# A change to a kernel

A Trainium2 kernel in Tile. Each change is traced through the code before it is run; then its result is given, and at the end why.

## The inputs

From the reference program:

~~~python
D_MODEL = 1024
BATCH = 1
SEQ = 1024
DEPTH = 1
MIX_WIDTH = D_MODEL
RET_HEADS = 4
RET_DK = MIX_WIDTH // (2 * RET_HEADS)
RET_DV = MIX_WIDTH // (2 * RET_HEADS)
RET_WIDTH = RET_HEADS * RET_DV
RET_CHUNK = 128
DIFF_HEADS = 4
DIFF_DQK = MIX_WIDTH // (4 * DIFF_HEADS)
DIFF_DV = 2 * DIFF_DQK
DIFF_WIDTH = DIFF_HEADS * DIFF_DV
Q_BLOCK = 128
IN_SPLITS = [RET_HEADS * RET_DK, RET_HEADS * RET_DK, RET_WIDTH, RET_WIDTH,
             DIFF_HEADS * 2 * DIFF_DQK, DIFF_HEADS * 2 * DIFF_DQK, DIFF_WIDTH]
IN_COLS = sum(IN_SPLITS)
IN_OFFSETS = [int(o) for o in np.cumsum(IN_SPLITS)[:-1]]
PEER_HEADS = 8
PEER_TOPK = 16
N_KEYS = 128
N_EXPERTS = N_KEYS * N_KEYS
PEER_DQ = 256
PEER_TOKEN_BLOCK = 128
RMS_EPS = 1e-6
NEG_INF = -1e30
kernel_name = "hybrid_retnet_diffattn_peer"
_drawn_inputs = setup_inputs
def setup_inputs(seed: int = 0) -> dict:
    key = jax.random.key(seed)
    ks = jax.random.split(key, 13)
    f = jnp.float32
    x = jax.random.normal(ks[0], (BATCH, SEQ, D_MODEL), f)
    norm_mix_g = 1.0 + 0.02 * jax.random.normal(ks[1], (DEPTH, D_MODEL), f)
    w_in = jax.random.normal(ks[2], (DEPTH, D_MODEL, IN_COLS), f) * D_MODEL ** -0.5
    diff_lambda = 0.1 * jax.random.normal(ks[3], (DEPTH, 4, DIFF_DQK), f)
    diff_subln_g = 1.0 + 0.02 * jax.random.normal(ks[4], (DEPTH, DIFF_DV), f)
    w_out = jax.random.normal(ks[5], (DEPTH, MIX_WIDTH, D_MODEL), f) * MIX_WIDTH ** -0.5
    norm_ffn_g = 1.0 + 0.02 * jax.random.normal(ks[6], (DEPTH, D_MODEL), f)
    peer_wq = jax.random.normal(ks[7], (DEPTH, D_MODEL, PEER_HEADS * PEER_DQ), f) * D_MODEL ** -0.5
    peer_subkeys = jax.random.normal(ks[8], (DEPTH, PEER_HEADS, 2, N_KEYS, PEER_DQ // 2), f) * (PEER_DQ // 2) ** -0.5
    peer_u = jax.random.normal(ks[9], (DEPTH, N_EXPERTS, D_MODEL), f) * D_MODEL ** -0.5
    peer_v = jax.random.normal(ks[10], (DEPTH, N_EXPERTS, D_MODEL), f) * PEER_TOPK ** -0.5
    final_norm_g = 1.0 + 0.02 * jax.random.normal(ks[11], (D_MODEL,), f)
    return {"x": x, "norm_mix_g": norm_mix_g, "w_in": w_in, "diff_lambda": diff_lambda,
            "diff_subln_g": diff_subln_g, "w_out": w_out, "norm_ffn_g": norm_ffn_g,
            "peer_wq": peer_wq, "peer_subkeys": peer_subkeys, "peer_u": peer_u,
            "peer_v": peer_v, "final_norm_g": final_norm_g}
def setup_inputs(seed=0):
    import zlib
    import numpy as np
    out = dict(_drawn_inputs(seed))
    spreads = {}
    factors = {'diff_lambda': 7.069, 'diff_subln_g': 4.006, 'norm_ffn_g': 9.808, 'final_norm_g': 8.041}
    for name, (base, spread) in spreads.items():
        noise = np.random.default_rng([zlib.crc32(name.encode()), seed]).standard_normal(out[name].shape)
        drawn = base * np.exp(spread * noise) if base else spread * noise
        out[name] = __import__('jax').numpy.asarray(drawn.astype(out[name].dtype))
    for name, factor in factors.items():
        out[name] = (out[name] * factor).astype(out[name].dtype)
    return out
~~~

## The kernel

This version passes the check below. Parts that the changes do not touch are left out, as marked.

~~~python
import math
from contextlib import ExitStack
from itertools import chain, islice
from types import SimpleNamespace
import numpy as np
import concourse.bass as bass
import concourse.tile as tile
from concourse import mybir
from concourse._compat import with_exitstack
from concourse.masks import make_identity
F32 = mybir.dt.float32
F32R = mybir.dt.float32r
F16 = mybir.dt.float16
BF = mybir.dt.bfloat16
I32 = mybir.dt.int32
U32 = mybir.dt.uint32
AF = mybir.ActivationFunctionType
ALU = mybir.AluOpType
AX = mybir.AxisListType
P = 128
T = 1024
D = 1024
NT = T // P
DC = D // P
H = 4
PH = 8
K = 16
HK = PH * K
NK = 128
EPS = 1e-6
NEG = -1e30
LOW = -3.4e38
GS = 2.0 ** 15
GROUPS = [(0, 3, False), (3, 5, True)]
DT = [t for g0, nt, d in GROUPS if d for t in range(g0, g0 + nt)]
ST = [t for g0, nt, d in GROUPS if not d for t in range(g0, g0 + nt)]
ND, NS = len(DT), len(ST)
TB = ND * P
GC = 32
NGC = TB // GC
GPAD = 128
EG = 4
KEEP = 4
RAW = 4
UG = 4
SPILL = 44
PACE = (2, 1)
SLOW = 4
PER = 2
NC2 = 80
TC = {"schedule_with_timeline_sim": True}
def shape_constants():
    lg = np.log1p(-np.exp2(-5.0 - np.arange(H)))
    j = np.arange(P)
    it = np.where(j[None, None, :] >= j[None, :, None],
                  np.exp(-lg[:, None, None] * (j[None, :, None] + 1.0)), 0.0)
    c = {
        "intra": it.transpose(1, 0, 2).reshape(P, H * P),
        "cross": np.exp(lg[None, :] * (j[:, None] + 1.0)),
        "kdec": np.exp(lg[None, :] * (P - 1.0 - j[:, None])),
        "mask": np.where(j[None, :] > j[:, None], NEG, 0.0),
        "iok": np.broadcast_to(np.arange(K)[None, :], (P, K)),
        "iop": np.broadcast_to(np.repeat(np.arange(NK), 2)[None, :], (P, 2 * NK)),
    }
    off, parts, at = {}, [], 0
    for n, a in c.items():
        off[n] = (at, at + a.shape[1])
        at += a.shape[1]
        parts.append(a)
    big = np.concatenate(parts, axis=1).astype(np.float32)
    slopes = np.exp2(-8.0 * (np.arange(H) + 1.0) / H)
    al = np.zeros((3, H * P + T), np.float32)
    rel = np.arange(T) - (T - P)
    for h in range(H):
        al[0, h * P:(h + 1) * P] = -slopes[h] * j
        al[1:, h * P:(h + 1) * P] = slopes[h]
    al[0, H * P:] = 1.0
    al[1, H * P:] = 128.0 * np.floor(rel / 128.0)
    al[2, H * P:] = rel - 128.0 * np.floor(rel / 128.0)
    return big, off, al, [float(np.exp(g * P)) for g in lg]
BIG, OFF, ALB, CDEC = shape_constants()
@with_exitstack
def layer_kernel(ctx, tc, x, wt, wn, wo, wq, sk, ut, u, v, gmix, gffn, gfin, gsub, dlam, consts, alb, out):
    nc = tc.nc
    V, A, PE, G, SY = nc.vector, nc.scalar, nc.tensor, nc.gpsimd, nc.sync
# ... lines 86 to 89 left out
    dv_d = tc.dram_tile([NT, P, H * P], F32, name="dv_d")
    g_d = tc.dram_tile([NGC, P, NK * GC + GPAD], F32, name="g_d")
    cp = ctx.enter_context(tc.tile_pool(name="cp", bufs=1))
    ident = cp.tile([P, P], F32, name="ident")
    make_identity(nc, ident)
    identb = cp.tile([P, P], BF, name="identb")
    V.tensor_copy(identb, ident)
    iop = cp.tile([P, NK, 2], F16, name="iop")
    iok = cp.tile([P, K], F16, name="iok")
    one = cp.tile([P, 1, 1], U32, name="one")
    V.memset(one, 1)
    eps = cp.tile([P, 1], F32, name="eps")
    V.memset(eps, EPS)
    idxA = [cp.tile([P, HK], I32, name=f"idx{t}") for t in range(NS)]
    gA = [cp.tile([P, HK], F32, name=f"gA{t}") for t in range(NS)]
    S = cp.tile([P, H, P], F32, name="S")
    def rstd(pool, ms, n, name):
        r = pool.tile(list(ms.shape), F32, tag="rs_" + name, name="rs_" + name, bufs=2)
        A.activation(r, ms, AF.Sqrt, bias=eps, scale=1.0 / n)
        V.reciprocal(r, r)
        return r
    def front(m, pp, cst, g0, nt, dense, late):
        n = nt * P
        first, last = g0 == 0, g0 + nt == NT
        halves = [(0, n)] if n <= 512 else [(0, n // 2), (n // 2, n)]
        def bankA(name):
            return pp.tile([P, 2, 512], F32, tag="A", bufs=2, name=name)
        def bankB(name):
            return pp.tile([P, 512], F32, tag="B", bufs=2, name=name)
        def bankT(name):
            return pp.tile([P, 512], F32, tag="T", bufs=2, name=name)
        def big(shape, name, dt=F32):
            return m.tp.tile(shape, dt, tag="big", bufs=m.nbig, name=name)
        def chunk(src, shape):
            raw = wp.tile(shape, F32, tag="raw", bufs=RAW, name="wraw")
            SY.dma_start(raw, src)
            hi = wp.tile(shape, F32R, tag="uh", bufs=2, name="whi")
            A.activation(hi, raw, AF.Copy)
            lo = wp.tile(shape, F32R, tag="ul", bufs=2, name="wlo")
            V.tensor_sub(lo, raw, hi.bitcast(F32))
            return hi, lo
        def mm(ps, a, b, start, stop):
            PE.matmul(ps, a[0], b[0], start=start, stop=False)
            PE.matmul(ps, a[0], b[1], start=False, stop=False)
            PE.matmul(ps, a[1], b[0], start=False, stop=stop)
        def at(ops, *ix):
            return [o[ix] for o in ops]
        def proj_t(src, xs):
            w = chunk(src, [P, DC, P])
            res = []
            for a, b in halves:
                ps = bankT("psT")[:, :b - a]
                for dc in range(DC):
                    mm(ps, at(w, slice(None), dc), at(xs, slice(None), dc, slice(a, b)), dc == 0, dc == DC - 1)
                res.append((a, b, ps))
            return res
        def proj_n(srcs, xs, done):
            ps = []
            while len(ps) < nt:
                if nt - len(ps) == 1 and dense:
                    ps.append(bankT("psN1"))
                else:
                    two = bankA("psN2")
                    ps += [two[:, 0], two[:, 1]]
            for c, src in enumerate(srcs):
                w = chunk(src, [P, 2, 512])
                for t in range(nt):
                    for k in range(2):
                        dc = 2 * c + k
                        mm(ps[t], at(xs, slice(None), dc, slice(t * P, (t + 1) * P)), at(w, slice(None), k),
                           dc == 0, dc == DC - 1)
                if c < len(srcs) - 1:
                    yield
            for t in range(nt):
                done(t, ps[t])
            yield
        def split_t(src_of, name):
            th = m.hp.tile([P, DC, n], F32R, tag="hTh", name=name + "h")
            tl = m.hp.tile([P, DC, n], F32R, tag="hTl", name=name + "l")
            for t in range(nt):
                src = src_of(t)
                srcs = src if isinstance(src, tuple) else (src[:, :512], src[:, 512:])
                for q in range(2):
                    ps = bankB("psX").rearrange("p (c t) -> p c t", c=4)
                    for c in range(4):
                        PE.transpose(ps[:, c], srcs[q][:, c * P:(c + 1) * P], ident)
                    dst = th[:, 4 * q:4 * q + 4, t * P:(t + 1) * P]
                    A.activation(dst, ps, AF.Copy)
                    V.tensor_sub(tl[:, 4 * q:4 * q + 4, t * P:(t + 1) * P], ps, dst.bitcast(F32))
                yield
            return th, tl
        gm = big([P, D], "gmix")
        SY.dma_start(gm, gmix.to_broadcast([P, D]))
        def normed(t):
            ms = m.tp.tile([P, 1], F32, tag="ms", bufs=2, name="ms")
            xt = big([P, D], "xt")
            SY.dma_start(xt, x[g0 + t])
            jk = big([P, D], "jk", BF)
            A.activation(jk, xt, AF.Square, accum_out=ms)
            r = rstd(m.tp, ms, D, "x")
            V.scalar_tensor_tensor(xt, xt, r, gm, op0=ALU.mult, op1=ALU.mult)
            return xt
        hx = yield from split_t(normed, "h")
        rv = m.vp.tile([P, nt, 512], F32, tag="rv", name="rv")
        def put_dv(t, ps):
            dvt = big([P, 512], "dvt")
            A.activation(dvt, ps, AF.Copy)
            SY.dma_start(dv_d[g0 + t], dvt)
        yield from proj_n([wn[c] for c in range(4)], hx, lambda t, ps: A.activation(rv[:, t], ps, AF.Copy))
        yield from proj_n([wn[8 + c] for c in range(4)], hx, put_dv)
        yield "projected"
        fp = m.fp
        yd = fp.tile([P, nt, 512], F32, tag="yd", name="yd")
        msr = fp.tile([P, nt, H], F32, name="msr")
        msd = fp.tile([P, nt, H], F32, name="msd")
        def retention(h):
            qT = wp.tile([P, n], F32, tag="ga", bufs=2, name="qT")
            for a, b, ps in proj_t(wt[2 * h], hx):
                A.activation(qT[:, a:b], ps, AF.Copy)
            yield
            kT = fp.tile([P, n], F32, tag="kT", bufs=2, name="kT")
            for a, b, ps in proj_t(wt[2 * h + 1], hx):
                A.activation(kT[:, a:b], ps, AF.Copy, scale=P ** -0.5)
            yield
            for t in range(nt):
                tg = g0 + t
                sl = slice(t * P, (t + 1) * P)
                vt = rv[:, t, h * P:(h + 1) * P]
                pa = bankT("pa")
                PE.matmul(pa[:, :P], kT[:, sl], qT[:, sl], start=True, stop=True)
                am = fp.tile([P, P], F32, tag="at", bufs=2, name="am")
                V.tensor_mul(am, pa[:, :P], cst["intra"][:, h])
                if tg < NT - 1:
                    PE.transpose(pa[:, P:2 * P], kT[:, sl], ident)
                    kn = fp.tile([P, P], F32, tag="kn", bufs=2, name="kn")
                    A.activation(kn, pa[:, P:2 * P], AF.Copy, scale=cst["kdec"][:, h:h + 1])
                po = bankT("po")
                PE.matmul(po[:, :P], am, vt, start=True, stop=(tg == 0))
                if tg:
                    PE.matmul(po[:, :P], qT[:, sl], S[:, h], start=False, stop=True)
                if tg < NT - 1:
                    PE.matmul(po[:, P:2 * P], kn, vt, start=True, stop=True)
                    if tg:
                        V.scalar_tensor_tensor(S[:, h], S[:, h], CDEC[h], po[:, P:2 * P], op0=ALU.mult, op1=ALU.add)
                    else:
                        V.tensor_copy(S[:, h], po[:, P:2 * P])
                jk = fp.tile([P, P], BF, tag="jk", bufs=2, name="jk")
                A.activation(jk, po[:, :P], AF.Square, scale=cst["cross"][:, h:h + 1],
                             accum_out=msr[:, t, h:h + 1])
                A.activation(vt, po[:, :P], AF.Copy, scale=cst["cross"][:, h:h + 1])
                yield
        def attention(h):
            L = (g0 + nt) * P
            lo0 = g0 * P
            q2 = [fp.tile([P, n], F32R, tag=f"q2{m}", bufs=1, name=f"q2{m}") for m in range(2)]
            for a, b, ps in proj_t(wt[8 + 2 * h], hx):
                for m in range(2):
                    own, oth = slice(64 * m, 64 * m + 64), slice(64 - 64 * m, 128 - 64 * m)
                    A.activation(q2[m][own, a:b], ps[own], AF.Copy, scale=0.125)
                    V.scalar_tensor_tensor(q2[m][oth, a:b], ps[own], 0.125, q2[m][own, a:b].bitcast(F32),
                                           op0=ALU.mult, op1=ALU.subtract)
            yield
            kd2 = fp.tile([P, 2, L], F32R, tag="R", name="kd")
            kd = [kd2[:, m] for m in range(2)]
            kl = fp.tile([P, L], F32R, tag="kl", name="kl")
            if not first:
                for m, tl in enumerate(kd + [kl]):
                    G.dma_start(tl[:, :lo0], kd_d[h, m][:, :lo0])
            dvh = fp.tile([P, g0 + nt, P], F32, tag="dvh", bufs=1, name="dvh")
            SY.dma_start(dvh, dv_d[:g0 + nt, :, h * P:(h + 1) * P].rearrange("t p c -> p t c"))
            for a, b, ps in proj_t(wt[8 + 2 * h + 1], hx):
                sl = slice(lo0 + a, lo0 + b)
                for m in range(2):
# ... lines 263 to 266 left out
            if not last:
                for m, tl in enumerate(kd + [kl]):
                    SY.dma_start(kd_d[h, m][:, lo0:L], tl[:, lo0:].bitcast(F32))
            yield
            for t in range(nt):
                tg = g0 + t
                Lq = (tg + 1) * P
                e, Z = [], fp.tile([P, 4], F32, tag="Z", bufs=2, name="Z")
                for m in range(2):
                    pr = slice(m * 64, (m + 1) * 64)
                    ps = bankA("psS")
                    ql = slice(t * P, (t + 1) * P)
                    for b in range((Lq + 511) // 512):
# ... lines 280 to 286 left out
                        if diag:
                            PE.matmul(o[:, c1 - c0 - P:], identb, cst["mask"], start=False, stop=True)
                    flat = ps.rearrange("p a b -> p (a b)")[:, :Lq]
                    V.tensor_reduce(Z[:, 2 + m:3 + m], flat, axis=AX.X, op=ALU.max, negate=True)
                    em = big([P, Lq], f"e{m}")
                    A.activation(em, flat, AF.Exp, bias=Z[:, 2 + m:3 + m], accum_out=Z[:, m:m + 1])
                    e.append(em)
                rz = fp.tile([P, 3], F32, tag="rz", bufs=2, name="rz")
                V.reciprocal(rz[:, :2], Z[:, :2])
                V.tensor_scalar(rz[:, 2:3], rz[:, 1:2], Z[:, 0:1], cst["nlam"], op0=ALU.mult, op1=ALU.mult)
                V.scalar_tensor_tensor(e[0], e[1], rz[:, 2:3], e[0], op0=ALU.mult, op1=ALU.add)
# ... lines 298 to 305 left out
                for b in range(tg + 1):
                    PE.matmul(po[:, :P], aT[:, b], dvh[:, b], start=(b == 0), stop=(b == tg))
                jk = fp.tile([P, P], BF, tag="jk", bufs=2, name="jk")
                A.activation(jk, po[:, :P], AF.Square, scale=rz[:, 0:1], accum_out=msd[:, t, h:h + 1])
                A.activation(yd[:, t, h * P:(h + 1) * P], po[:, :P], AF.Copy, scale=rz[:, 0:1])
                yield
        yield from retention(0)
        for h in range(H):
            yield from weave(attention(h), retention(h + 1) if h < H - 1 else iter(()))
        rg = fp.tile([P, nt, 512], F32, tag="R", name="rg")
# ... lines 316 to 327 left out
        x2 = [p.tile([P, nt, 512], F32, tag=tg, name="x2" + tg) for p, tg in ((m.vp, "rv"), (fp, "R"))]
# ... lines 329 to 335 left out
        def normed2(t):
            ms = fp.tile([P, 2], F32, tag="ms2", bufs=2, name="ms2")
# ... lines 338 to 340 left out
            mt = fp.tile([P, 1], F32, tag="ms", bufs=2, name="mt")
# ... lines 342 to 350 left out
        nx = yield from split_t(normed2, "n")
        late.nx = nx
        yield "routing"
        tv = fp.tile([P, nt, PH, 2, K], F32, tag="yd", name="tv")
        ti = fp.tile([P, nt, PH, 2, K], U32, tag="R", name="ti")
        for hp in range(2 * PH):
            h = hp // 2
            qT = wp.tile([P, n], F32, tag="ga", bufs=2, name="pqT")
            for a, b, ps in proj_t(wq[hp], nx):
                A.activation(qT[:, a:b], ps, AF.Copy)
            skt = fp.tile([P, NK], F32, tag="skt", bufs=1, name="skt")
            SY.dma_start(skt, sk[hp])
            sc = fp.tile([P, nt, NK], F32, tag="kT", bufs=2, name="sc")
# ... lines 364 to 378 left out
            if hp % 2:
                V.tensor_copy(late.tf[:, :nt, h], ti[:, :, h])
                cd = fp.tile([P, nt, NC2], F32, tag="kl", name="cd")
# ... lines 382 to 393 left out
    class Routed:
        def __init__(self, rp, nt, sfx):
            self.tf = rp.tile([P, nt, PH, 2, K], F16, name="tf" + sfx)
            self.cv = rp.tile([P, nt, PH, K], F32, name="cv" + sfx)
            self.ci = rp.tile([P, nt, PH, K], U32, name="ci" + sfx)
    def decode(rp, late, t, eqs=("eq", 1), tmp="tmp"):
        tmps = rp.tile([P, 8, PH, K], U32, tag=tmp, bufs=1, name="tmps")
        row, col, sh, up = (tmps[:, i] for i in range(4))
        shf, ce = tmps[:, 4].bitcast(F32), tmps[:, 5].bitcast(F32)
        V.tensor_single_scalar(row, late.ci[:, t], 4, op=ALU.logical_shift_right)
        V.tensor_single_scalar(col, late.ci[:, t], K - 1, op=ALU.bitwise_and)
        V.tensor_scalar(shf, row, 1.0, -1.0, op0=ALU.max, op1=ALU.mult)
        V.tensor_scalar_add(sh, shf, 5.0)
        V.tensor_tensor(up, col, sh, op=ALU.logical_shift_right)
        V.tensor_tensor(row, one.to_broadcast([P, PH, K]), row, op=ALU.logical_shift_left)
        V.tensor_single_scalar(row, row, 1, op=ALU.logical_shift_right)
        c2 = rp.tile([P, 2, PH * K, 2], F16, tag="c2", bufs=1, name="c2")
        def two(a):
            return a.rearrange("p h k -> p (h k)")[:, :, None].to_broadcast([P, PH * K, 2])
        V.tensor_tensor(c2[:, 0], two(row), two(up), op=ALU.add)
        V.tensor_tensor(up, up, sh, op=ALU.logical_shift_left)
        V.tensor_tensor(c2[:, 1], two(col), two(up), op=ALU.subtract)
        ij = []
        for p in range(2):
            eq = rp.tile([P, PH, K, K], F16, tag=eqs[0], bufs=eqs[1], name="eq")
            V.tensor_tensor(eq.rearrange("p h k (a b) -> p (h k) a b", b=2),
                            iok.rearrange("p (a b) -> p a b", b=2)[:, None].to_broadcast([P, PH * K, K // 2, 2]),
                            c2[:, p, :, None].to_broadcast([P, PH * K, K // 2, 2]), op=ALU.is_equal)
            V.tensor_tensor(eq, eq, late.tf[:, t, :, p, None, :].to_broadcast([P, PH, K, K]), op=ALU.mult)
            w = K // 2
            while w > 1:
                V.tensor_add(eq[:, :, :, :w], eq[:, :, :, :w], eq[:, :, :, w:2 * w])
                w //= 2
            iF = tmps[:, 6 + p].bitcast(F32)
            V.tensor_add(iF, eq[:, :, :, 0], eq[:, :, :, 1])
            ij.append(iF)
        V.tensor_sub(ce, late.cv[:, t], late.cv[:, t, :, 0:1].to_broadcast([P, PH, K]))
        A.activation(ce, ce, AF.Exp)
        zs = rp.tile([P, PH], F32, tag="zs", bufs=1, name="zs")
        V.tensor_reduce(zs, ce, axis=AX.X, op=ALU.add)
        V.reciprocal(zs, zs)
        return ij[0], ij[1], ce, zs[:, :, None].to_broadcast([P, PH, K])
    def sparse_routes(rp, late, g0, nt, *rooms):
        for lt in range(nt):
            t = ST.index(g0 + lt)
            i1, i2, ce, zi = decode(rp, late, lt, *rooms)
            V.tensor_mul(gA[t].rearrange("p (h k) -> p h k", h=PH), ce, zi)
            V.scalar_tensor_tensor(i1, i1, float(NK), i2, op0=ALU.mult, op1=ALU.add)
            V.tensor_copy(idxA[t].rearrange("p (h k) -> p h k", h=PH), i1)
            yield
    def dense_routes(rp, gp, pp, late):
        for t in range(ND):
            i1, i2, ce, zi = decode(rp, late, t)
            V.tensor_mul(ce, ce, zi)
            ps = pp.tile([P, 4, P], F32, tag="B", bufs=2, name="psR")
            for c, src in enumerate((i1, i2, ce)):
                PE.transpose(ps[:, c], src.rearrange("p h k -> p (h k)"), ident)
            r = rp.tile([P, 4, P], F16, tag="rt", bufs=2, name="rt")
            A.activation(r[:, 0:2], ps[:, 0:2], AF.Copy)
            A.activation(r[:, 2], ps[:, 2], AF.Copy, scale=GS)
            V.scalar_tensor_tensor(r[:, 3], ps[:, 2], GS, r[:, 2], op0=ALU.mult, op1=ALU.subtract)
            yield
            yield from build_g(gp, pp, r, t)
    def build_g(gp, pp, r, tb):
        for s in range(P // GC):
            st = gp.tile([P, NK, GC], F32, tag="st", bufs=2, name="st")
            for q in range(GC // 8):
                t0 = s * GC + q * 8
                oh = gp.tile([P, 4, 4, NK, 2], F16, tag="oh", bufs=2, name="oh")
                def tk(c):
                    return r[:, c, t0:t0 + 8].rearrange("p (a b) -> p a b", b=2)[:, :, None].to_broadcast([P, 4, NK, 2])
# ... lines 465 to 469 left out
                for b in range(2):
                    ps = pp.tile([P, 4, P], F32, tag="BT"[b], bufs=2, name="psG")
# ... lines 472 to 480 left out
    def front_consts(fp, wp):
        cst = {}
        def big(shape, name):
            return wp.tile(shape, F32, tag="raw", bufs=RAW, name=name)
        def bcast(nme, src, w):
            t = fp.tile([P, w], F32, name=nme)
            SY.dma_start(t, src.to_broadcast([P, w]))
            cst[nme] = t
        bcast("gsub", gsub, P)
        A.mul(cst["gsub"], cst["gsub"], 0.8)
        def part(nm, keep=False):
            a, b = OFF[nm]
            s = fp.tile([P, b - a], F32, name="c_" + nm) if keep else big([P, b - a], "c_" + nm)
            SY.dma_start(s, big_c[:, a:b])
            return s
# ... lines 496 to 499 left out
        mb = fp.tile([P, P], BF, name="maskb")
        V.tensor_copy(mb, part("mask"))
        cst["mask"] = mb
        ab = fp.tile([3, H * P + T], BF, name="ab")
# ... lines 504 to 511 left out
        lp = big([P, 4, 64], "lp")
# ... lines 513 to 515 left out
        ls = fp.tile([P, 3], F32, name="ls")
# ... lines 517 to 519 left out
        nl = fp.tile([P, 1], F32, name="nlam")
# ... lines 521 to 523 left out
    def pool(name, es=ctx, **kw):
        return es.enter_context(tc.tile_pool(name=name, bufs=1, reuse_waits="tile", **kw))
    def weave(a, b, na=1, nb=1):
        i = j = 0
        while a is not None or b is not None:
            if b is None or (a is not None and i * nb <= j * na):
                i += 1
                try:
                    yield next(a)
                except StopIteration:
                    a = None
            else:
                j += 1
                try:
                    yield next(b)
                except StopIteration:
                    b = None
    def last_dve():
        ins = nc.cur_bb.bb.instructions
        return next(i for i in reversed(ins) if i.engine == V.engine).name
    gates = []
    def gated(g):
        for y in g:
            gates.extend([last_dve()] * PER)
            yield y
    def run(g):
        for _ in g:
            pass
    def until(g, mark):
        for y in g:
            if y == mark:
                return
            yield y
    sp = pool("sp")
    lp = pool("lp")
    wp = pool("wp")
    cst = front_consts(cp, wp)
    HB = TB // 2
    (s0, sn, _), (d0, dn, _) = GROUPS
    late = Routed(lp, dn, "d")
    units = [(t, hf) for t in range(ND) for hf in range(2)]
    def load_u(ei):
        raw = wp.tile([P, DC, P], F32, tag="raw", bufs=RAW, name="uraw")
        SY.dma_start(raw, ut[ei])
        uh = wp.tile([P, DC, P], F32R, tag="uh", bufs=2, name="uh")
        A.activation(uh, raw, AF.Copy)
        ul = wp.tile([P, DC, P], F32R, tag="ul", bufs=2, name="ul")
        V.tensor_sub(ul, raw, uh.bitcast(F32))
        return uh, ul
    def experts_in(ei, bank):
        uh, ul = load_u(ei)
        xh, xl = late.nx
        ga = wp.tile([P, TB], F32, tag="ga", bufs=2, name="ga")
        for hf in range(2):
            sl = slice(hf * HB, (hf + 1) * HB)
            ps = bank(hf)[:, :HB]
            for dc in range(DC):
                PE.matmul(ps, uh[:, dc], xh[:, dc, sl], start=(dc == 0), stop=False)
                PE.matmul(ps, uh[:, dc], xl[:, dc, sl], start=False, stop=False)
                PE.matmul(ps, ul[:, dc], xh[:, dc, sl], start=False, stop=(dc == DC - 1))
            A.activation(ga[:, sl], ps, AF.Gelu)
        return ga
    def spills(pf):
        for ei in range(SPILL):
            two = pf.tile([P, 2, 512], F32, tag="A", bufs=2, name="psHs")
            SY.dma_start(hs_d[ei], experts_in(ei, lambda hf: two[:, hf]))
            yield
    with ExitStack() as es:
        pf = pool("pf", es, space=bass.MemoryType.PSUM)
        ms, md = SimpleNamespace(), SimpleNamespace()
        with ExitStack() as e2:
            fs = pool("fs", e2)
            ms.tp = ms.hp = ms.vp = ms.fp = fs
            ms.nbig = md.nbig = 4
            md.tp, md.hp, md.vp = fs, wp, lp
            lates = Routed(fs, sn, "s")
            gs = front(ms, pf, cst, s0, sn, False, lates)
            gd = front(md, pf, cst, d0, dn, True, late)
            run(until(gs, "routing"))
            run(weave(chain(gs, sparse_routes(fs, lates, s0, sn, ("big", 4), "rv")), until(gd, "projected"), 19, 13))
        with ExitStack() as e2:
            fd = pool("fd", e2)
            md.tp = md.fp = fd
            md.nbig = 4
            run(gated(until(gd, "routing")))
            gh = spills(pf)
            run(weave(gd, islice(gh, 16 // SLOW), SLOW, 1))
        gp = pool("gp", es)
        run(weave(dense_routes(gp, gp, pf, late), gh, *PACE))
        gates.append(last_dve())
    pd = pool("pd", space=bass.MemoryType.PSUM)
    kept = {un: pd.tile([P, 512], F32, name=f"kp{i}") for i, un in enumerate(units[:KEEP])}
    dp = pool("dp")
    gfb = lp.tile([P, D], F32, tag="rv", name="gfb")
    SY.dma_start(gfb, gfin.to_broadcast([P, D]))
    def finish(pl, acc, t, j):
        m = pl.tile([P, 1], F32, tag="fms", bufs=2, name="fms")
        A.activation(j, acc, AF.Square, accum_out=m)
        r = rstd(pl, m, D, "f")
        V.scalar_tensor_tensor(j, acc, r, gfb, op0=ALU.mult, op1=ALU.mult)
        SY.dma_start(out[t], j)
    acc = {}
    for un in units[KEEP:]:
        acc[un] = dp.tile([P, 512], F32, name=f"acc{un[0]}{un[1]}")
        SY.dma_start(acc[un], x2_d[DT[un[0]]][:, 512 * un[1]:512 * (un[1] + 1)])
    NG = NK // EG
    for g in range(NG):
        gt = dp.tile([P, NGC, EG, GC], F32, tag="gt", bufs=1, name="gt")
        SY.dma_start(gt.rearrange("p c e t -> p c (e t)"),
                     g_d[:, :, g * EG * GC:(g + 1) * EG * GC].rearrange("c p x -> p c x"))
        Wh, Wl, Vh, Vl = [], [], [], []
        def vmm(ps, un, e, start, stop):
            sl = slice(un[0] * P, (un[0] + 1) * P)
            so = slice(un[1] * 512, (un[1] + 1) * 512)
            PE.matmul(ps, Wh[e][:, sl], Vh[e][:, so], start=start, stop=False)
            PE.matmul(ps, Wh[e][:, sl], Vl[e][:, so], start=False, stop=False)
            PE.matmul(ps, Wl[e][:, sl], Vh[e][:, so], start=False, stop=stop)
        for e in range(EG):
            ei = g * EG + e
            if ei < SPILL:
                ga = wp.tile([P, TB], F32, tag="ga", bufs=2, name="gl")
                SY.dma_start(ga, hs_d[ei])
            else:
                ga = experts_in(ei, lambda hf: pd.tile([P, 512], F32, tag="H", bufs=2, name="psH"))
            gv = ga.rearrange("p (c t) -> p c t", t=GC)
            V.tensor_mul(gv, gv, gt[:, :, e])
            wh = dp.tile([P, TB], F32R, tag="wh", bufs=EG, name="wh")
            A.activation(wh, ga, AF.Copy)
            wl = dp.tile([P, TB], F32R, tag="wl", bufs=EG, name="wl")
            V.tensor_sub(wl, ga, wh.bitcast(F32))
            vr = wp.tile([P, D], F32, tag="raw", bufs=RAW, name="vraw")
            SY.dma_start(vr, v[ei * P:(ei + 1) * P])
            vh = dp.tile([P, D], F32R, tag="vh", bufs=EG, name="vh")
            A.activation(vh, vr, AF.Copy)
            vl = dp.tile([P, D], F32R, tag="vl", bufs=EG, name="vl")
            V.tensor_sub(vl, vr, vh.bitcast(F32))
            Wh.append(wh), Wl.append(wl), Vh.append(vh), Vl.append(vl)
        for es in (range(EG - 1), (EG - 1,)):
            for un in kept:
                for e in es:
                    vmm(kept[un], un, e, g == 0 and e == 0, g == NG - 1 and e == EG - 1)
        for un in units[KEEP:]:
            ps = pd.tile([P, 512], F32, tag="V", bufs=2, name="psV")
            for e in range(EG):
                vmm(ps, un, e, e == 0, e == EG - 1)
            V.tensor_add(acc[un], ps, acc[un])
    for t in range(ND):
        a = wp.tile([P, D], F32, tag="raw", bufs=RAW, name="fa")
# ... lines 672 to 678 left out
        finish(dp, a, DT[t], wp.tile([P, D], F32, tag="raw", bufs=RAW, name="fin"))
    nth = 0
    def gate(ins):
        nonlocal nth
        tc.add_manual_dep(ins.ins, gates[min(nth, len(gates) - 1)],
                          mybir.DependencyInfo(mybir.DependencyClass.NoSync, mybir.DependencyReason.DATA),
                          reason="pace of the gathered experts")
        nth += 1
    for t in range(NS):
        xt = sp.tile([P, D], F32, tag="sx", name="sx")
        SY.dma_start(xt, xn_d[t])
        ac = sp.tile([P, D], F32, tag="sa", name="sa")
        SY.dma_start(ac, x2_d[ST[t]])
        hs = sp.tile([P, HK], F32, tag="shs", name="shs")
        for k in range(HK):
            ug = sp.tile([P, D], F32, tag="ug", bufs=UG, name="ug")
# ... lines 695 to 699 left out
        for k in range(HK):
            vg = sp.tile([P, D], F32, tag="ug", bufs=UG, name="vg")
# ... lines 702 to 704 left out
        finish(sp, ac, ST[t], sp.tile([P, D], F32, tag="ug", bufs=UG, name="sfin"))
# ... lines 706 to 717 left out
    wq = peer_wq[0].reshape(DC, P, 16, P).transpose(2, 1, 0, 3).reshape(16, P, D)
# ... lines 719 to 726 left out
def kernel(**inputs):
    import concourse.bacc as bacc
    from concourse.bass_utils import run_bass_kernel_spmd
    arrays = {n: np.ascontiguousarray(a) for n, a in layouts(**{n: np.asarray(a) for n, a in inputs.items()}).items()}
    nc = bacc.Bacc("TRN2", target_bir_lowering=False, num_devices=1)
    args = {n: nc.dram_tensor("in_" + n, a.shape, mybir.dt.from_np(a.dtype), kind="ExternalInput").ap()
            for n, a in arrays.items()}
    res = nc.dram_tensor("out_0", (NT, P, D), F32, kind="ExternalOutput").ap()
    with tile.TileContext(nc, **TC) as tc:
        layer_kernel(tc, **args, out=res)
    r = run_bass_kernel_spmd(nc, [{"in_" + n: a for n, a in arrays.items()}], core_ids=[0])
    return r.results[0]["out_0"].reshape(1, T, D)
~~~

## The check

Each version is built for the chip and then run in the instruction-level simulator with its race detector on. The run must end, and the outputs must be finite and agree with the reference within bounds. A version can fail by a data race, a semaphore race, a deadlock, NaN or inf, wrong values, a read of memory that it has not written, or a refusal by the build. The simulator fills memory that was never written with NaN and refuses most reads of bytes that still belong to an earlier tile. Tile gives a tile its slot at its first write; tiles of one tag take their slots in the order in which the code first writes them, while other ready work may be reordered; a deadlock over slots is found when the kernel is built.

## Change 1, to the kernel above

~~~diff
--- before.py
+++ after.py
@@ -43,10 +43,10 @@
 KEEP = 4
 RAW = 4
 UG = 4
-SPILL = 44
+SPILL = 46
 PACE = (2, 1)
 SLOW = 4
-PER = 2
+PER = (1.75, 0.0)
 NC2 = 80
 TC = {"schedule_with_timeline_sim": True}
 def shape_constants():
@@ -116,8 +116,6 @@
             return pp.tile([P, 2, 512], F32, tag="A", bufs=2, name=name)
         def bankB(name):
             return pp.tile([P, 512], F32, tag="B", bufs=2, name=name)
-        def bankT(name):
-            return pp.tile([P, 512], F32, tag="T", bufs=2, name=name)
         def big(shape, name, dt=F32):
             return m.tp.tile(shape, dt, tag="big", bufs=m.nbig, name=name)
         def chunk(src, shape):
@@ -134,11 +132,11 @@
             PE.matmul(ps, a[1], b[0], start=False, stop=stop)
         def at(ops, *ix):
             return [o[ix] for o in ops]
-        def proj_t(src, xs):
+        def proj_t(src, xs, tags="TT"):
             w = chunk(src, [P, DC, P])
             res = []
-            for a, b in halves:
-                ps = bankT("psT")[:, :b - a]
+            for (a, b), tag in zip(halves, tags):
+                ps = pp.tile([P, 512], F32, tag=tag, name="psT")[:, :b - a]
                 for dc in range(DC):
                     mm(ps, at(w, slice(None), dc), at(xs, slice(None), dc, slice(a, b)), dc == 0, dc == DC - 1)
                 res.append((a, b, ps))
@@ -147,7 +145,7 @@
             ps = []
             while len(ps) < nt:
                 if nt - len(ps) == 1 and dense:
-                    ps.append(bankT("psN1"))
+                    ps.append(pp.tile([P, 512], F32, tag="R", name="psN1"))
                 else:
                     two = bankA("psN2")
                     ps += [two[:, 0], two[:, 1]]
@@ -198,50 +196,54 @@
         yield from proj_n([wn[c] for c in range(4)], hx, lambda t, ps: A.activation(rv[:, t], ps, AF.Copy))
         yield from proj_n([wn[8 + c] for c in range(4)], hx, put_dv)
         yield "projected"
-        fp = m.fp
+        fp, ap = m.fp, m.ap
         yd = fp.tile([P, nt, 512], F32, tag="yd", name="yd")
+        big([P, D], "low")
         msr = fp.tile([P, nt, H], F32, name="msr")
         msd = fp.tile([P, nt, H], F32, name="msd")
-        def retention(h):
+        L = (g0 + nt) * P
+        lo0 = g0 * P
+        ops = {}
+        def ret_proj(h):
             qT = wp.tile([P, n], F32, tag="ga", bufs=2, name="qT")
             for a, b, ps in proj_t(wt[2 * h], hx):
                 A.activation(qT[:, a:b], ps, AF.Copy)
             yield
-            kT = fp.tile([P, n], F32, tag="kT", bufs=2, name="kT")
+            kT = ap.tile([P, n], F32, tag="kT", bufs=2, name="kT")
             for a, b, ps in proj_t(wt[2 * h + 1], hx):
                 A.activation(kT[:, a:b], ps, AF.Copy, scale=P ** -0.5)
-            yield
+            ops[h] = [qT, kT]
+            yield
+        def retention(h):
+            qT, kT = ops[h][:2]
             for t in range(nt):
                 tg = g0 + t
                 sl = slice(t * P, (t + 1) * P)
                 vt = rv[:, t, h * P:(h + 1) * P]
-                pa = bankT("pa")
-                PE.matmul(pa[:, :P], kT[:, sl], qT[:, sl], start=True, stop=True)
-                am = fp.tile([P, P], F32, tag="at", bufs=2, name="am")
-                V.tensor_mul(am, pa[:, :P], cst["intra"][:, h])
+                bank = pp.tile([P, 4, P], F32, tag="R", name="ret")
+                PE.matmul(bank[:, 0], kT[:, sl], qT[:, sl], start=True, stop=True)
+                am = ap.tile([P, P], F32, tag="at", bufs=2, name="am")
+                V.tensor_mul(am, bank[:, 0], cst["intra"][:, h])
                 if tg < NT - 1:
-                    PE.transpose(pa[:, P:2 * P], kT[:, sl], ident)
-                    kn = fp.tile([P, P], F32, tag="kn", bufs=2, name="kn")
-                    A.activation(kn, pa[:, P:2 * P], AF.Copy, scale=cst["kdec"][:, h:h + 1])
-                po = bankT("po")
-                PE.matmul(po[:, :P], am, vt, start=True, stop=(tg == 0))
+                    PE.transpose(bank[:, 1], kT[:, sl], ident)
+                    kn = ap.tile([P, P], F32, tag="kn", bufs=2, name="kn")
+                    A.activation(kn, bank[:, 1], AF.Copy, scale=cst["kdec"][:, h:h + 1])
+                PE.matmul(bank[:, 2], am, vt, start=True, stop=(tg == 0))
                 if tg:
-                    PE.matmul(po[:, :P], qT[:, sl], S[:, h], start=False, stop=True)
+                    PE.matmul(bank[:, 2], qT[:, sl], S[:, h], start=False, stop=True)
                 if tg < NT - 1:
-                    PE.matmul(po[:, P:2 * P], kn, vt, start=True, stop=True)
+                    PE.matmul(bank[:, 3], kn, vt, start=True, stop=True)
                     if tg:
-                        V.scalar_tensor_tensor(S[:, h], S[:, h], CDEC[h], po[:, P:2 * P], op0=ALU.mult, op1=ALU.add)
+                        V.scalar_tensor_tensor(S[:, h], S[:, h], CDEC[h], bank[:, 3], op0=ALU.mult, op1=ALU.add)
                     else:
-                        V.tensor_copy(S[:, h], po[:, P:2 * P])
-                jk = fp.tile([P, P], BF, tag="jk", bufs=2, name="jk")
-                A.activation(jk, po[:, :P], AF.Square, scale=cst["cross"][:, h:h + 1],
+                        V.tensor_copy(S[:, h], bank[:, 3])
+                jk = ap.tile([P, P], BF, tag="jk", bufs=2, name="jk")
+                A.activation(jk, bank[:, 2], AF.Square, scale=cst["cross"][:, h:h + 1],
                              accum_out=msr[:, t, h:h + 1])
-                A.activation(vt, po[:, :P], AF.Copy, scale=cst["cross"][:, h:h + 1])
+                A.activation(vt, bank[:, 2], AF.Copy, scale=cst["cross"][:, h:h + 1])
                 yield
-        def attention(h):
-            L = (g0 + nt) * P
-            lo0 = g0 * P
-            q2 = [fp.tile([P, n], F32R, tag=f"q2{m}", bufs=1, name=f"q2{m}") for m in range(2)]
+        def att_proj(h):
+            q2 = [ap.tile([P, n], F32R, tag=f"q2{m}", bufs=2, name=f"q2{m}") for m in range(2)]
             for a, b, ps in proj_t(wt[8 + 2 * h], hx):
                 for m in range(2):
                     own, oth = slice(64 * m, 64 * m + 64), slice(64 - 64 * m, 128 - 64 * m)
@@ -249,14 +251,12 @@
                     V.scalar_tensor_tensor(q2[m][oth, a:b], ps[own], 0.125, q2[m][own, a:b].bitcast(F32),
                                            op0=ALU.mult, op1=ALU.subtract)
             yield
-            kd2 = fp.tile([P, 2, L], F32R, tag="R", name="kd")
+            kd2 = ap.tile([P, 2, L], F32R, tag="kd", name="kd") if h % 2 else fp.tile([P, 2, L], F32R, tag="R", name="kd")
             kd = [kd2[:, m] for m in range(2)]
-            kl = fp.tile([P, L], F32R, tag="kl", name="kl")
+            kl = ap.tile([P, L], F32R, tag="kl", bufs=2, name="kl")
             if not first:
                 for m, tl in enumerate(kd + [kl]):
                     G.dma_start(tl[:, :lo0], kd_d[h, m][:, :lo0])
-            dvh = fp.tile([P, g0 + nt, P], F32, tag="dvh", bufs=1, name="dvh")
-            SY.dma_start(dvh, dv_d[:g0 + nt, :, h * P:(h + 1) * P].rearrange("t p c -> p t c"))
             for a, b, ps in proj_t(wt[8 + 2 * h + 1], hx):
                 sl = slice(lo0 + a, lo0 + b)
                 for m in range(2):
@@ -267,14 +267,20 @@
             if not last:
                 for m, tl in enumerate(kd + [kl]):
                     SY.dma_start(kd_d[h, m][:, lo0:L], tl[:, lo0:].bitcast(F32))
-            yield
+            ops[h] += [q2, kd, kl]
+            yield
+        def attention(h):
+            q2, kd, kl = ops[h][2:]
+            dvh = ap.tile([P, g0 + nt, P], F32, tag="dvh", bufs=1, name="dvh")
+            SY.dma_start(dvh, dv_d[:g0 + nt, :, h * P:(h + 1) * P].rearrange("t p c -> p t c"))
             for t in range(nt):
                 tg = g0 + t
                 Lq = (tg + 1) * P
-                e, Z = [], fp.tile([P, 4], F32, tag="Z", bufs=2, name="Z")
+                e, Z = [], ap.tile([P, 4], F32, tag="Z", bufs=2, name="Z")
+                both = bankA("psS") if Lq <= 512 else None
                 for m in range(2):
                     pr = slice(m * 64, (m + 1) * 64)
-                    ps = bankA("psS")
+                    ps = bankA("psS") if both is None else both[:, m:m + 1]
                     ql = slice(t * P, (t + 1) * P)
                     for b in range((Lq + 511) // 512):
                         c0, c1 = b * 512, min(Lq, b * 512 + 512)
@@ -287,11 +293,16 @@
                         if diag:
                             PE.matmul(o[:, c1 - c0 - P:], identb, cst["mask"], start=False, stop=True)
                     flat = ps.rearrange("p a b -> p (a b)")[:, :Lq]
-                    V.tensor_reduce(Z[:, 2 + m:3 + m], flat, axis=AX.X, op=ALU.max, negate=True)
+                    if both is None:
+                        V.tensor_reduce(Z[:, 2 + m:3 + m], flat, axis=AX.X, op=ALU.max, negate=True)
+                    elif m == 1:
+                        V.tensor_reduce(Z[:, 2:4], both[:, :, :Lq], axis=AX.X, op=ALU.max, negate=True)
+                    e.append(flat)
+                for m in range(2):
                     em = big([P, Lq], f"e{m}")
-                    A.activation(em, flat, AF.Exp, bias=Z[:, 2 + m:3 + m], accum_out=Z[:, m:m + 1])
-                    e.append(em)
-                rz = fp.tile([P, 3], F32, tag="rz", bufs=2, name="rz")
+                    A.activation(em, e[m], AF.Exp, bias=Z[:, 2 + m:3 + m], accum_out=Z[:, m:m + 1])
+                    e[m] = em
+                rz = ap.tile([P, 3], F32, tag="rz", bufs=2, name="rz")
                 V.reciprocal(rz[:, :2], Z[:, :2])
                 V.tensor_scalar(rz[:, 2:3], rz[:, 1:2], Z[:, 0:1], cst["nlam"], op0=ALU.mult, op1=ALU.mult)
                 V.scalar_tensor_tensor(e[0], e[1], rz[:, 2:3], e[0], op0=ALU.mult, op1=ALU.add)
@@ -305,13 +316,17 @@
                 po = bankB("pov")
                 for b in range(tg + 1):
                     PE.matmul(po[:, :P], aT[:, b], dvh[:, b], start=(b == 0), stop=(b == tg))
-                jk = fp.tile([P, P], BF, tag="jk", bufs=2, name="jk")
+                jk = ap.tile([P, P], BF, tag="jk", bufs=2, name="jk")
                 A.activation(jk, po[:, :P], AF.Square, scale=rz[:, 0:1], accum_out=msd[:, t, h:h + 1])
                 A.activation(yd[:, t, h * P:(h + 1) * P], po[:, :P], AF.Copy, scale=rz[:, 0:1])
                 yield
-        yield from retention(0)
+        yield from ret_proj(0)
+        yield from att_proj(0)
         for h in range(H):
-            yield from weave(attention(h), retention(h + 1) if h < H - 1 else iter(()))
+            tiles = weave(retention(h), attention(h))
+            nxt = chain(ret_proj(h + 1), att_proj(h + 1)) if h < H - 1 else iter(())
+            yield from weave(tiles, nxt, 2 * nt, 4)
+        yield "mixed"
         rg = fp.tile([P, nt, 512], F32, tag="R", name="rg")
         yield from proj_n([wn[4 + c] for c in range(4)], hx,
                           lambda t, ps: A.activation(rg[:, t], ps, AF.Silu))
@@ -348,6 +363,7 @@
             if not dense:
                 SY.dma_start(xn_d[ST.index(g0 + t)], xt)
             return xt
+        m.hp = m.np
         nx = yield from split_t(normed2, "n")
         late.nx = nx
         yield "routing"
@@ -356,7 +372,7 @@
         for hp in range(2 * PH):
             h = hp // 2
             qT = wp.tile([P, n], F32, tag="ga", bufs=2, name="pqT")
-            for a, b, ps in proj_t(wq[hp], nx):
+            for a, b, ps in proj_t(wq[hp], nx, "TR"):
                 A.activation(qT[:, a:b], ps, AF.Copy)
             skt = fp.tile([P, NK], F32, tag="skt", bufs=1, name="skt")
             SY.dma_start(skt, sk[hp])
@@ -378,7 +394,7 @@
                 V.max_index(b[:, 8:], a[:, 8:], s)
             if hp % 2:
                 V.tensor_copy(late.tf[:, :nt, h], ti[:, :, h])
-                cd = fp.tile([P, nt, NC2], F32, tag="kl", name="cd")
+                cd = fp.tile([P, nt, NC2], F32, tag="kl", bufs=2, name="cd")
                 for o, i0, ni, nj in ((0, 0, 2, 16), (32, 2, 2, 8), (48, 4, 4, 4), (64, 8, 8, 2)):
                     V.tensor_tensor(cd[:, :, o:o + ni * nj].rearrange("p t (i j) -> p t i j", j=nj),
                                     tv[:, :, h, 0, i0:i0 + ni, None].to_broadcast([P, nt, ni, nj]),
@@ -392,12 +408,12 @@
                     V.max_index(b[:, 8:], a[:, 8:], c)
             yield
     class Routed:
-        def __init__(self, rp, nt, sfx):
-            self.tf = rp.tile([P, nt, PH, 2, K], F16, name="tf" + sfx)
-            self.cv = rp.tile([P, nt, PH, K], F32, name="cv" + sfx)
-            self.ci = rp.tile([P, nt, PH, K], U32, name="ci" + sfx)
-    def decode(rp, late, t, eqs=("eq", 1), tmp="tmp"):
-        tmps = rp.tile([P, 8, PH, K], U32, tag=tmp, bufs=1, name="tmps")
+        def __init__(self, rp, nt, sfx, tags=("tf", "cv", "ci")):
+            self.tf = rp.tile([P, nt, PH, 2, K], F16, tag=tags[0], name="tf" + sfx)
+            self.cv = rp.tile([P, nt, PH, K], F32, tag=tags[1], name="cv" + sfx)
+            self.ci = rp.tile([P, nt, PH, K], U32, tag=tags[2], name="ci" + sfx)
+    def decode(rp, late, t, eqs=("eq", 1), tmp=("tmp", 1), cs=("c2", 1)):
+        tmps = rp.tile([P, 8, PH, K], U32, tag=tmp[0], bufs=tmp[1], name="tmps")
         row, col, sh, up = (tmps[:, i] for i in range(4))
         shf, ce = tmps[:, 4].bitcast(F32), tmps[:, 5].bitcast(F32)
         V.tensor_single_scalar(row, late.ci[:, t], 4, op=ALU.logical_shift_right)
@@ -407,7 +423,7 @@
         V.tensor_tensor(up, col, sh, op=ALU.logical_shift_right)
         V.tensor_tensor(row, one.to_broadcast([P, PH, K]), row, op=ALU.logical_shift_left)
         V.tensor_single_scalar(row, row, 1, op=ALU.logical_shift_right)
-        c2 = rp.tile([P, 2, PH * K, 2], F16, tag="c2", bufs=1, name="c2")
+        c2 = rp.tile([P, 2, PH * K, 2], F16, tag=cs[0], bufs=cs[1], name="c2")
         def two(a):
             return a.rearrange("p h k -> p (h k)")[:, :, None].to_broadcast([P, PH * K, 2])
         V.tensor_tensor(c2[:, 0], two(row), two(up), op=ALU.add)
@@ -468,7 +484,7 @@
                 V.tensor_tensor(oh[:, 2], oh[:, 1], tk(2), op=ALU.mult)
                 V.tensor_tensor(oh[:, 3], oh[:, 1], tk(3), op=ALU.mult)
                 for b in range(2):
-                    ps = pp.tile([P, 4, P], F32, tag="BT"[b], bufs=2, name="psG")
+                    ps = pp.tile([P, 4, P], F32, tag="B", bufs=2, name="psG")
                     for k in range(4):
                         tt = 4 * b + k
                         for c in (2, 3):
@@ -542,9 +558,13 @@
         ins = nc.cur_bb.bb.instructions
         return next(i for i in reversed(ins) if i.engine == V.engine).name
     gates = []
-    def gated(g):
+    def gated(g, per):
+        due = 0.0
         for y in g:
-            gates.extend([last_dve()] * PER)
+            due += per
+            while due >= 1.0:
+                gates.append(last_dve())
+                due -= 1.0
             yield y
     def run(g):
         for _ in g:
@@ -593,28 +613,34 @@
         ms, md = SimpleNamespace(), SimpleNamespace()
         with ExitStack() as e2:
             fs = pool("fs", e2)
-            ms.tp = ms.hp = ms.vp = ms.fp = fs
+            ms.tp = ms.vp = ms.fp = fs
+            ms.hp = md.hp = md.np = wp
             ms.nbig = md.nbig = 4
-            md.tp, md.hp, md.vp = fs, wp, lp
-            lates = Routed(fs, sn, "s")
+            md.tp, md.vp = fs, lp
+            lates = Routed(sp, sn, "s", ("sx", "sa", "shs"))
             gs = front(ms, pf, cst, s0, sn, False, lates)
             gd = front(md, pf, cst, d0, dn, True, late)
+            with ExitStack() as e3:
+                ms.ap = pool("fa", e3)
+                run(until(gs, "mixed"))
+            ms.np = pool("fn", e2)
             run(until(gs, "routing"))
-            run(weave(chain(gs, sparse_routes(fs, lates, s0, sn, ("big", 4), "rv")), until(gd, "projected"), 19, 13))
+            run(weave(gs, until(gd, "projected"), 16, 13))
         with ExitStack() as e2:
             fd = pool("fd", e2)
-            md.tp = md.fp = fd
-            md.nbig = 4
-            run(gated(until(gd, "routing")))
+            md.tp = md.ap = md.fp = fd
+            ug = ("ug", UG)
+            run(gated(weave(until(gd, "routing"), sparse_routes(sp, lates, s0, sn, ug, ug, ug), 6, 1), PER[0]))
             gh = spills(pf)
             run(weave(gd, islice(gh, 16 // SLOW), SLOW, 1))
         gp = pool("gp", es)
-        run(weave(dense_routes(gp, gp, pf, late), gh, *PACE))
+        run(gated(weave(dense_routes(gp, gp, pf, late), gh, *PACE), PER[1]))
         gates.append(last_dve())
     pd = pool("pd", space=bass.MemoryType.PSUM)
     kept = {un: pd.tile([P, 512], F32, name=f"kp{i}") for i, un in enumerate(units[:KEEP])}
     dp = pool("dp")
-    gfb = lp.tile([P, D], F32, tag="rv", name="gfb")
+    wide = lp.tile([P, 5, 512], F32, tag="rv", name="wide")
+    gfb = wide[:, :2].rearrange("p a b -> p (a b)")
     SY.dma_start(gfb, gfin.to_broadcast([P, D]))
     def finish(pl, acc, t, j):
         m = pl.tile([P, 1], F32, tag="fms", bufs=2, name="fms")
@@ -623,8 +649,8 @@
         V.scalar_tensor_tensor(j, acc, r, gfb, op0=ALU.mult, op1=ALU.mult)
         SY.dma_start(out[t], j)
     acc = {}
-    for un in units[KEEP:]:
-        acc[un] = dp.tile([P, 512], F32, name=f"acc{un[0]}{un[1]}")
+    for i, un in enumerate(units[KEEP:]):
+        acc[un] = wide[:, 2 + i] if i < 3 else lp.tile([P, 512], F32, tag="tf cv ci".split()[i - 3], name=f"acc{i}")
         SY.dma_start(acc[un], x2_d[DT[un[0]]][:, 512 * un[1]:512 * (un[1] + 1)])
     NG = NK // EG
     for g in range(NG):
@@ -647,26 +673,28 @@
                 ga = experts_in(ei, lambda hf: pd.tile([P, 512], F32, tag="H", bufs=2, name="psH"))
             gv = ga.rearrange("p (c t) -> p c t", t=GC)
             V.tensor_mul(gv, gv, gt[:, :, e])
-            wh = dp.tile([P, TB], F32R, tag="wh", bufs=EG, name="wh")
+            wh = dp.tile([P, TB], F32R, tag="wh", bufs=EG + 1, name="wh")
             A.activation(wh, ga, AF.Copy)
-            wl = dp.tile([P, TB], F32R, tag="wl", bufs=EG, name="wl")
+            wl = dp.tile([P, TB], F32R, tag="wl", bufs=EG + 1, name="wl")
             V.tensor_sub(wl, ga, wh.bitcast(F32))
             vr = wp.tile([P, D], F32, tag="raw", bufs=RAW, name="vraw")
             SY.dma_start(vr, v[ei * P:(ei + 1) * P])
-            vh = dp.tile([P, D], F32R, tag="vh", bufs=EG, name="vh")
+            vh = dp.tile([P, D], F32R, tag="vh", bufs=EG + 1, name="vh")
             A.activation(vh, vr, AF.Copy)
-            vl = dp.tile([P, D], F32R, tag="vl", bufs=EG, name="vl")
+            vl = dp.tile([P, D], F32R, tag="vl", bufs=EG + 1, name="vl")
             V.tensor_sub(vl, vr, vh.bitcast(F32))
             Wh.append(wh), Wl.append(wl), Vh.append(vh), Vl.append(vl)
-        for es in (range(EG - 1), (EG - 1,)):
-            for un in kept:
-                for e in es:
-                    vmm(kept[un], un, e, g == 0 and e == 0, g == NG - 1 and e == EG - 1)
-        for un in units[KEEP:]:
-            ps = pd.tile([P, 512], F32, tag="V", bufs=2, name="psV")
-            for e in range(EG):
-                vmm(ps, un, e, e == 0, e == EG - 1)
-            V.tensor_add(acc[un], ps, acc[un])
+        for part in (units[:KEEP // 2], units[KEEP:], units[KEEP // 2:KEEP]):
+            if part[0] in kept:
+                for e in range(EG):
+                    for un in part:
+                        vmm(kept[un], un, e, g == 0 and e == 0, g == NG - 1 and e == EG - 1)
+                continue
+            for un in part:
+                ps = pd.tile([P, 512], F32, tag="V", bufs=2, name="psV")
+                for e in range(EG):
+                    vmm(ps, un, e, e == 0, e == EG - 1)
+                V.tensor_add(acc[un], ps, acc[un])
     for t in range(ND):
         a = wp.tile([P, D], F32, tag="raw", bufs=RAW, name="fa")
         for hf in range(2):
~~~

### Trace

1. Hunks in order.
 - Constants: SPILL 46, PER a pair.
 - `bankT` goes; `proj_t` takes PSUM tags "TT" at the pool default of one buffer; `psN1` moves to PSUM tag "R".
 - `front`: projections split into `ret_proj`/`att_proj`, handed on through `ops`; retention uses one bank "R"; many tiles move to `ap`; q2 and kl get two buffers; odd heads' kd gets its own tag; an unwritten tile "low"; a "mixed" mark.
 - Attention: `both` bank pair, exps after both maxima.
 - `m.hp = m.np`; routing projections use "TR"; cd gets two buffers.
 - `Routed`/`decode` take tags; `psG` moves to tag "B".
 - `gated` accumulates a fraction.
 - Driver: pools fa and fn; `lates` in sp; `sparse_routes` moves to the fd phase.
 - Tail: `wide` holds gfb and three accumulators, three more use tf/cv/ci; wh/wl/vh/vl get five buffers; the vmm order changes.

2. PSUM total. In pf: A is 2 x 2 banks, B is 2, T is 1, R is 1: eight. In pd: four kept, H 2, V 2: eight. Both fit exactly on the printed lines.

3. `proj_t` with T at one buffer. For n = 640 the halves are (0,320) and (320,640). The second half's first matmul needs the slot whose readers (`A.activation(qT[:, a:b], ps...)`) come later in the code. Is that a cycle? The first half's copy needs only the first half's matmuls and the qT slot; it runs on ScalarE, while the wait sits on TensorE. In ScalarE's FIFO it precedes the second half's copy. In `att_proj` the Scalar and Vector readers of half one also precede those of half two. There is no loop; overlap is lost, not progress. For n = 384 there is one half, and `zip` stops there.

4. Retention in one bank. For tg = 0: matmul into `bank[:, 0]`, Vector read, transpose into 1, Scalar read, matmul start into 2, start into 3. For tg = 4: an accumulating matmul into 2 comes between. Does another start clear 2's bits before its accumulation? The Trainium skill says a first_mm clears bits, not data, over the whole 2 KiB bank. Columns 0 and 1 are written before 2's start, because `am` comes from column 0 and TensorE writes land in issue order; `bank[:, 3]` comes after the accumulation, and its start leaves column 2's data intact. Column 0 has been read before 2 starts. Same-bank accesses of different engines are serialized by Tile within the tensor, so there is no collision. The next tile waits for the bank, after column 3 has updated S. The numbers hold.

5. Projection hand-over. `ops[h] = [qT, kT]` and then `ops[h] += [q2, kd, kl]` run in `chain(ret_proj(h+1), att_proj(h+1))`, woven within head h. `q2, kd, kl = ops[h][2:]` runs at head h+1, when that weave is exhausted; head 0 is done up front. Slots: qT in ga, two buffers, h and h+1 live; kT, q2 and kl likewise. kd: head 0 R, head 1 kd, head 2 R after attention(0), head 3 kd after attention(1). dvh has one buffer, written at the start of attention(h), after attention(h-1). Each wait points to finished code, so no slot cycle appears.

6. `both`. For Lq = 384, `both[:, m:m+1]` is [P,1,512], flattened and cut to 384; the two maps use separate banks. At m = 1 one reduce takes [P,2,384] to `Z[:, 2:4]`, the columns the exps read. At Lq = 640 two A tiles live until their exps, with two slots. Lines 280 to 286 are left out; the indexing there is unseen. Loop variable `m` is local to `attention`, while `big` uses the outer one.

7. Pools and marks. `fp, ap = m.fp, m.ap` runs on resumption after "projected"; `ms.ap` is set before `until(gs, "mixed")`, and `md.ap` before gd resumes. fa closes at "mixed", after the last fa tile. hx of the sparse group is in wp's hTh; gd's h tiles reuse it only after gs has passed "routing", whose rg projection was the last printed hx reader. The sparse nx is in fn, open through e2; the dense nx takes the slot in wp that the finished dense hx had.

8. `lates` in sp: tf 1536 bytes under sx, cv 1536 under sa, ci 1536 under shs (grown from 512). `sparse_routes` reads them in the fd phase; the later `sx` load waits for their release. With `ug = ("ug", UG)`, tmps 4096, c2 1024 and two eq of 4096 fill four slots of 4096. The next token tile's tmps needs one of these four slots free; the last readers of the tiles in them, up to `V.tensor_mul(gA...)` and the idxA steps, are earlier in the code. Gathers take ug after that. idxA and gA are written before their use.

9. Gates. `due` gains 1.75 per yield, so one or two entries each; with 0.0 none are added, and the closing `gates.append(last_dve())` supplies the last. Each gate is an earlier Vector instruction than the gathers, none depending on a gather.

10. Tail memory. `wide` is [P,5,512] under lp's rv (10240 bytes, as x2 had). Six units: i = 0..2 use columns 2..4, i = 3..5 use tf/cv/ci with 2048 of 2560 bytes; `late` is last read in `dense_routes`. gfb covers columns 0..1 contiguously. x2_d feeds all six before the adds.

11. Space, printed tiles, small ones at 32 bytes. cp about 12512; sp 4096+4096+1536+16384+160 = 26272; lp 10240+7680 = 17920; wp 16384+16384+5120+40960 = 78848; together 135552.
 - dp: gt 10240, wh/wl 25600, vh/vl 40960, small 128 = 76928; total 212480.
 - fd: big 16384, yd 10240, R 10240, kT 5120, q2 10240, kd 8192, kl 8192, dvh 4096, at/kn/jk/skt 3072, small roughly 1000; about 76800, total near 212350.
 Against about 208 KiB, both fit, by hundreds of bytes. Hidden tiles in lines 695 to 704 and in `front_consts` cannot be added, so this stays the open risk.

12. vmm order. For kept, e is outer, un inner; start only at g = 0, e = 0, stop at g = 31, e = 3; each unit has its own bank. The parts cover 0..1, 4..9, 2..3: all ten. Five buffers for four live tiles only loosen waits.

13. `big([P, D], "low")` is never written, so it takes no slot under the first-write rule. `psG` alternates in two B buffers, with psR before it; psR's readers precede. In the woven phase gd's `psN1` holds R while gs's single-half `proj_t` uses only T.

14. Weighing. No printed line yields a race, a cycle or a stale read. The riskiest new access is the shared R bank, closed by TensorE issue order plus Tile's same-bank serialization; next is the SBUF margin, which fits on the printed tiles. The forecast is a pass, with a build refusal over space as the main alternative.

Verdict before the run: it passes the check (chance of passing: 75 in 100).

### Result

The version passed the check.

## Why change 1 passed

A near version deadlocked:

~~~text
DeadlockException: Deadlock detected!
Tile sx_24014 (needed by I-24015, InstDMACopy from kernel.py::719) is waiting for a slot of tag 'sx' (without tag= or offset=, a tile's tag is its name) of pool 'sp' (bufs=1); all of that tag's slots are held by tfs_143.
Tile sa_24016 (needed by I-24017, InstDMACopy from kernel.py::721) is waiting for a slot of tag 'sa' (without tag= or offset=, a tile's tag is its name) of pool 'sp' (bufs=1); all of that tag's slots are held by cvs_144.
Tile psT_2643 (needed by I-2644, InstMatmult from kernel.py::132) is waiting for a slot of tag 'T' of pool 'pf' (bufs=1); all of that tag's slots are held by psN1_2599.
[cut]
~~~

From that version to this one:

~~~diff
--- before.py
+++ after.py
@@ -117,6 +117,4 @@
         def bankB(name):
             return pp.tile([P, 512], F32, tag="B", bufs=2, name=name)
-        def bankT(name):
-            return pp.tile([P, 512], F32, tag="T", name=name)
         def big(shape, name, dt=F32):
             return m.tp.tile(shape, dt, tag="big", bufs=m.nbig, name=name)
@@ -148,5 +146,5 @@
             while len(ps) < nt:
                 if nt - len(ps) == 1 and dense:
-                    ps.append(bankT("psN1"))
+                    ps.append(pp.tile([P, 512], F32, tag="R", name="psN1"))
                 else:
                     two = bankA("psN2")
@@ -375,5 +373,5 @@
             h = hp // 2
             qT = wp.tile([P, n], F32, tag="ga", bufs=2, name="pqT")
-            for a, b, ps in proj_t(wq[hp], nx, "TR" if hp % 2 or dense else "RT"):
+            for a, b, ps in proj_t(wq[hp], nx, "TR"):
                 A.activation(qT[:, a:b], ps, AF.Copy)
             skt = fp.tile([P, NK], F32, tag="skt", bufs=1, name="skt")
~~~

The easiest place to break is `weave(gs, until(gd, "projected"), 16, 13)`. There gd's `proj_n` (nt = 5, dense) keeps two A pairs plus `psN1`, accumulating over four chunks with yields between. gs's routing `proj_t` asks for PSUM in the same stretch.

Now `psN1` takes tag "R". gs has n = 384, so `halves` has one entry and `zip(halves, tags)` with "TR" uses only T. gs's retention ended before "mixed" and gd's starts after "projected", so nobody else wants R.

The near version put `psN1` in `bankT`, tag T with one buffer, and gave the sparse group "TR" for odd hp: T again. The message names that pair: psT waits for T, held by `psN1`. The return edge is cut off; likely `psT`'s stalled weights hold `uh`/`ul` slots (two each) that `proj_n`'s later chunks need before `psN1` can finish. The waits on tfs and cvs follow, since `sparse_routes` needs the routing.

"RT" on even hp would also have met `psN1` in R, so the third hunk belongs to the cure (that mixture was not run). The kernel before change 1 gave T two buffers, leaving one beside `psN1`. The rule, from the message and code: an accumulator held across yields must not occupy a one-slot tag that the interleaved generator needs, where the accumulator's later chunks in turn need slots that the generator's stalled weights hold.

On a chip. No chip run of this version is shown, and a pass in the simulator leaves that open.

The trace in hindsight. The forecast was right. Step 13 decided it: "`psN1` holds R while gs's single-half `proj_t` uses only T", exactly the separation the near version lacked. It came late and briefly; step 14 ranked the retention bank as the riskiest access instead. Step 10's "`late` is last read in `dense_routes`" holds only for its tf, cv and ci tiles: `experts_in` still reads `late.nx` in the tail. The recounted eight PSUM banks, the 212480 bytes with dp and the 26272 bytes of sp agree with the code. Step 6 left lines 280 to 286 open and step 11 the hidden tiles; the pass settles both for build and simulator, and the unwritten "low" tile did no harm.

To carry over. When a PSUM tag drops to one buffer, list every tile of that tag held across a yield and every tile of the same tag that the woven generator writes meanwhile, counting which tags each group's halves really use.
